# A change to a kernel

A Trainium2 kernel in Tile. Each change is traced through the code before it is run; then its result is given, and at the end why.

## The inputs

From the reference program:

~~~python
D_MODEL = 1024
BATCH = 1
SEQ = 1024
DEPTH = 1
DEC_BATCH = 8
DEC_SEQ = 1
PAST_LEN = 2048
PAGE_SIZE = 128
HEAD_DIM = 64
HEADS_PER_GROUP = 4
GROUPS = ((128, 1), (512, 4), (2048, 16))
N_GROUPS = len(GROUPS)
N_HEADS = HEADS_PER_GROUP * N_GROUPS
ATTN_WIDTH = N_HEADS * HEAD_DIM
ATTN_OUT_WIDTH = HEADS_PER_GROUP * HEAD_DIM
ROT_DIM = HEAD_DIM // 4
ROPE_THETA = 500000.0
C_CONV = D_MODEL
CONV_WIDTH = 31
D_FF = 2816
FFN_CONV_WIDTH = 3
EPS = 1e-6
NEG = -1e30
IN_WIDTH = 2 * C_CONV + 3 * ATTN_WIDTH + 2 * D_MODEL
SPLITS = (C_CONV, 2 * C_CONV, 2 * C_CONV + ATTN_WIDTH, 2 * C_CONV + 2 * ATTN_WIDTH,
          2 * C_CONV + 3 * ATTN_WIDTH, 2 * C_CONV + 3 * ATTN_WIDTH + D_MODEL)
kernel_name = 'hybrid_conformer_conv_dilated_swa_convffn_step'
_drawn_inputs = setup_inputs
def setup_inputs(seed: int = 0) -> dict:
    key = jax.random.key(seed)
    ks = iter(jax.random.split(key, 32))
    def nrm(shape, scale):
        return scale * jax.random.normal(next(ks), shape, jnp.float32)
    L = DEPTH
    w0, w1, w2 = GROUPS[0][0], GROUPS[1][0], GROUPS[2][0]
    kvs = lambda w: (L, DEC_BATCH, min(w, PAST_LEN), HEADS_PER_GROUP, HEAD_DIM)
    return {
        'x_prompt': nrm((BATCH, SEQ, D_MODEL), 1.0),
        'x_sample': nrm((DEC_BATCH, DEC_SEQ, D_MODEL), 1.0),
        'state_conv': nrm((L, DEC_BATCH, CONV_WIDTH - 1, C_CONV), 0.5),
        'cache_k_w128': nrm(kvs(w0), 1.0),
        'cache_v_w128': nrm(kvs(w0), 1.0),
        'cache_k_w512': nrm(kvs(w1), 1.0),
        'cache_v_w512': nrm(kvs(w1), 1.0),
        'cache_k_w2048': nrm(kvs(w2), 1.0),
        'cache_v_w2048': nrm(kvs(w2), 1.0),
        'state_ffn_conv': nrm((L, DEC_BATCH, FFN_CONV_WIDTH - 1, 2 * D_FF), 1.0),
        'g_mix': 1.0 + nrm((L, D_MODEL), 0.05),
        'w_in': nrm((L, D_MODEL, IN_WIDTH), D_MODEL ** -0.5),
        'w_dw': nrm((L, CONV_WIDTH, C_CONV), CONV_WIDTH ** -0.5),
        'b_dw': nrm((L, C_CONV), 0.02),
        'ln_g': 1.0 + nrm((L, C_CONV), 0.05),
        'ln_b': nrm((L, C_CONV), 0.02),
        'w_conv_out': nrm((L, C_CONV, D_MODEL), C_CONV ** -0.5),
        'w_attn_out': nrm((L, ATTN_OUT_WIDTH, D_MODEL), ATTN_OUT_WIDTH ** -0.5),
        'w_out': nrm((L, D_MODEL, D_MODEL), D_MODEL ** -0.5),
        'g_ffn': 1.0 + nrm((L, D_MODEL), 0.05),
        'w_up': nrm((L, D_MODEL, 2 * D_FF), D_MODEL ** -0.5),
        'w_fdw': nrm((L, FFN_CONV_WIDTH, 2 * D_FF), FFN_CONV_WIDTH ** -0.5),
        'b_fdw': nrm((L, 2 * D_FF), 0.02),
        'w_down': nrm((L, D_FF, D_MODEL), D_FF ** -0.5),
        'g_final': 1.0 + nrm((D_MODEL,), 0.05),
    }
def setup_inputs(seed=0):
    import zlib
    import numpy as np
    out = dict(_drawn_inputs(seed))
    spreads = {}
    factors = {'b_dw': 4.141, 'ln_g': 2.758, 'ln_b': 8.0, 'b_fdw': 4.031}
    for name, (base, spread) in spreads.items():
        noise = np.random.default_rng([zlib.crc32(name.encode()), seed]).standard_normal(out[name].shape)
        drawn = base * np.exp(spread * noise) if base else spread * noise
        out[name] = __import__('jax').numpy.asarray(drawn.astype(out[name].dtype))
    for name, factor in factors.items():
        out[name] = (out[name] * factor).astype(out[name].dtype)
    return out
~~~

## The kernel

This version passes the check below.

~~~python
from collections import deque
from contextlib import ExitStack
import numpy as np
import concourse.bass as bass
import concourse.tile as tile
from concourse import mybir
from concourse._compat import with_exitstack
F32 = mybir.dt.float32
F32R = mybir.dt.float32r
AF = mybir.ActivationFunctionType
ALU = mybir.AluOpType
AX = mybir.AxisListType
P = 128
DM = 1024
SEQ = 1024
NS = 8
T = SEQ + NS
NC3 = 3
CW = T // NC3
KB = DM // P
DFF = 2816
NPAIR = DFF // P
EPS = 1e-6
NEG = -1e30
DILS = (1, 4, 16)
WINS = (128, 512, 2048)
SLOT = 1056
NSLOT = 31
WB = 3
PSA = {"mm": 4, "s": 2, "t": 1, "o": 1}
PSB = {"s": 1, "t": 1}
FB = 3
GB = 4
LOW = 100000
EARLY = 300
TAPS = ((0, SEQ),)
HALF = 64
OW = 2 * HALF + 4
CHUNKS = ((0, 2), (2, 6), (6, 10), (10, 14), (14, 18), (18, 22))
@with_exitstack
def trunk_step(ctx: ExitStack, tc: tile.TileContext, A: dict):
    nc = tc.nc
    PS = bass.MemoryType.PSUM
    DR = bass.MemoryType.DRAM
    const = ctx.enter_context(tc.tile_pool(name="const", bufs=1))
    wp = ctx.enter_context(tc.tile_pool(name="wp", bufs=2))
    blk = ctx.enter_context(tc.tile_pool(name="blk", bufs=NSLOT))
    small = ctx.enter_context(tc.tile_pool(name="small", bufs=2))
    dram = ctx.enter_context(tc.tile_pool(name="dram", bufs=1, space=DR))
    psb = [tc.alloc_tile_pool(name="psa", bufs=1, space=PS)]
    ph = [tc.alloc_tile_pool(name="ph0", bufs=2)]
    def scratch(name, tag, w=4 * P):
        return ph[0].tile([P, w], F32, tag=tag, name=name)
    def slot(name, dt=F32, w=T):
        return blk.tile([P, SLOT], dt, tag="blk", name=name)[:, :w]
    psn = [PSA]
    def bank(name, tag="mm"):
        return psb[0].tile([P, 512], F32, tag=tag, name=name, bufs=psn[0][tag])
    def wide(name):
        return psb[0].tile([P, NC3, 512], F32, tag="wide", name=name, bufs=2)
    def half_wide(name):
        return psb[0].tile([P, 512], F32, tag="wide", name=name, bufs=2)
    def v3(ap):
        return ap.rearrange("p (a b) -> p a b", a=NC3)
    later = deque()
    def pump(n=1):
        for _ in range(n):
            if later:
                later.popleft()()
    def drain():
        while later:
            later.popleft()()
    def cs(c):
        return slice(c * CW, (c + 1) * CW)
    def load_const(name, shape):
        t = const.tile(list(shape), F32, name=f"c_{name}")
        nc.sync.dma_start(t, A[name])
        return t
    def low(n=LOW):
        return tc.high_priority(-n)
    cache_jobs = []
    n_weights = [0]
    def load_w(src, name):
        raw = wp.tile([P, 1024], F32, tag="raw", name=f"raw_{name}")
        d = nc.sync.dma_start(raw, src)
        hi = wp.tile([P, 1024], F32R, tag="hi", name=f"hi_{name}", bufs=WB)
        lo = wp.tile([P, 1024], F32R, tag="lo", name=f"lo_{name}", bufs=WB)
        with tc.high_priority(EARLY):
            nc.scalar.activation(hi, raw, AF.Copy)
            nc.vector.tensor_tensor(out=lo, in0=raw, in1=hi.bitcast(F32), op=ALU.subtract)
        n_weights[0] += 1
        if n_weights[0] % 5 == 0 and cache_jobs:
            dst, s = cache_jobs.pop(0)
            c = nc.sync.dma_start(dst, s)
            tc.add_manual_dep(
                c.ins, d.ins.name,
                mybir.DependencyInfo(mybir.DependencyClass.NoSync, mybir.DependencyReason.DATA),
                reason="paced copies",
            )
        return hi, lo
    def product(ps, w, off, xh, xl, c):
        n = len(xh)
        for k in range(n):
            wh = w[0][:, (off + k) * P:(off + k + 1) * P]
            wl = w[1][:, (off + k) * P:(off + k + 1) * P]
            nc.tensor.matmul(ps[:, :CW], wh, xh[k][:, cs(c)], start=(k == 0), stop=False)
            nc.tensor.matmul(ps[:, :CW], wh, xl[k][:, cs(c)], start=False, stop=False)
            nc.tensor.matmul(ps[:, :CW], wl, xh[k][:, cs(c)], start=False, stop=(k == n - 1))
    def mm_blocks(jobs, xh, xl):
        for c in range(NC3):
            for w, off, name, evac in jobs:
                ps = bank(f"{name}_{c}")
                product(ps, w, off, xh, xl, c)
                evac(c, ps[:, :CW])
                pump(1 + len(later) // 10)
    def mm_wide(jobs, xh, xl, order):
        tiles = [wide(name) for _, _, name, _ in jobs]
        for j, c in order:
            w, off, _, evac = jobs[j]
            product(tiles[j][:, c, :], w, off, xh, xl, c)
            if c == NC3 - 1:
                evac(tiles[j][:, :, :CW])
    ONE = ((0, 0), (0, 1), (0, 2))
    TWO = ((0, 0), (1, 0), (0, 1), (1, 1), (0, 2), (1, 2))
    def split(src, hi, lo):
        nc.scalar.activation(hi, src, AF.Copy)
        nc.vector.tensor_tensor(out=lo, in0=src, in1=hi.bitcast(F32), op=ALU.subtract)
    ident = load_const("ident", [P, P])
    onesm = load_const("onesm", [P, P])
    mean_col = const.tile([P, 1], F32, name="mean_col")
    nc.vector.memset(mean_col, 1.0 / DM)
    TOFF = (0, 128, 216)
    ALL = (0, 1, 2)
    def token_mean(s_tile, groups, name):
        ps = bank(f"tm_{name}", "t")
        j = 0
        for c in groups:
            for off in TOFF:
                o = c * CW + off
                nc.tensor.matmul(ps[:, j:j + 1], s_tile[:, o:o + P], mean_col, start=True, stop=True)
                j += 1
        return ps[:, :j]
    def token_rstd(ps, name):
        n = ps.shape[-1]
        t = small.tile([P, 4, 9], F32, tag="rs", name=f"rs_{name}")
        v, y, r, u = (t[:, i, :n] for i in range(4))
        nc.vector.tensor_scalar(v, ps, 1.0, EPS, ALU.mult, ALU.add)
        nc.scalar.activation(y, v, AF.Sqrt)
        nc.vector.reciprocal(r, y)
        nc.vector.tensor_tensor(out=u, in0=r, in1=r, op=ALU.mult)
        nc.vector.tensor_tensor(out=u, in0=u, in1=v, op=ALU.mult)
        nc.vector.tensor_scalar(u, u, -0.5, 1.5, ALU.mult, ALU.add)
        nc.vector.tensor_tensor(out=r, in0=r, in1=u, op=ALU.mult)
        return r
    def spread(r, name):
        d = scratch(f"diag_{name}", "sm", 3 * P).rearrange("p (a b) -> p a b", a=3)
        nc.vector.tensor_tensor(
            out=d,
            in0=ident.unsqueeze(1).broadcast_to([P, 3, P]),
            in1=r.unsqueeze(2).broadcast_to([P, 3, P]),
            op=ALU.mult,
        )
        ps = bank(f"sp_{name}", "s")
        for j, off in enumerate(TOFF):
            nc.tensor.matmul(ps[:, off:off + P], onesm, d[:, j, :], start=True, stop=True)
        return ps[:, :CW]
    def add_square(s, x, sl, first, name):
        n = sl.stop - sl.start
        if first:
            nc.scalar.activation(s[:, sl], x[:, sl], AF.Square)
            return
        if n == CW:
            q = scratch(f"sq_{name}", "pr", CW)
        else:
            q = scratch(f"sq_{name}", "ca", T)
        nc.scalar.activation(q, x[:, sl], AF.Square)
        nc.vector.tensor_tensor(out=s[:, sl], in0=s[:, sl], in1=q, op=ALU.add)
    pv = load_const("pvec", [P, 7, KB])
    G_MIX, G_FFN, G_FIN, B_DW, LN_G, LN_B = range(6)
    def rms_apply(blocks, c, s, gi, outs_h, outs_l, name):
        rps = spread(token_rstd(token_mean(s, (c,), f"{name}{c}"), f"{name}{c}"), f"{name}{c}")
        for k in range(KB):
            t = scratch(f"nrm_{name}{k}{c}", "pk", CW)
            nc.vector.scalar_tensor_tensor(t, blocks[k][:, cs(c)], pv[:, gi, k:k + 1], rps, ALU.mult, ALU.mult)
            split(t, outs_h[k][:, cs(c)], outs_l[k][:, cs(c)])
    x_in = A["xT"]
    xs = [slot(f"x{k}") for k in range(KB)]
    for c in range(NC3):
        for k in range(KB):
            eng = (nc.sync, nc.scalar, nc.gpsimd)[k % 3] if c == 0 else nc.sync
            eng.dma_start(xs[k][:, cs(c)], x_in[k][:, cs(c)])
    hh = [slot(f"hh{k}", F32R) for k in range(KB)]
    hl = [slot(f"hl{k}", F32R) for k in range(KB)]
    s1 = slot("s1")
    for c in range(NC3):
        for k in range(KB):
            add_square(s1, xs[k], cs(c), k == 0, f"n1{k}{c}")
        rms_apply(xs, c, s1, G_MIX, hh, hl, "n1")
    wdw = load_const("w_dw", [P, KB, 31])
    wfd = load_const("w_fdw", [P, 2 * NPAIR, 3])
    bfd = load_const("b_fdw", [P, 2 * NPAIR])
    mask_b = load_const("mask_band", [P, 2 * P])
    mask_d = load_const("mask_diag", [P, P])
    sel = load_const("sel", [2 * NS, NS])
    hsum = const.tile([P, KB, NS], F32, name="hsum")
    for i in range(2):
        t = slot(f"hist{i}", F32, 960).rearrange("p (k b t) -> p k b t", k=4, b=NS)
        nc.sync.dma_start(t, A["conv_hist"][:, i * 960:(i + 1) * 960].rearrange("p (k b t) -> p k b t", k=4, b=NS))
        with low():
            for k in range(4):
                nc.vector.tensor_tensor(out=t[:, k], in0=t[:, k],
                                        in1=wdw[:, 4 * i + k, 0:30].unsqueeze(1).broadcast_to([P, NS, 30]), op=ALU.mult)
            nc.vector.tensor_reduce(out=hsum[:, 4 * i:4 * i + 4, :], in_=t, op=ALU.add, axis=AX.X)
    rope_c, rope_s = slot("rope_c"), slot("rope_s")
    nc.sync.dma_start(rope_c, A["rope"][0])
    nc.sync.dma_start(rope_s, A["rope"][1])
    def rows_copy(dst, src, b0, b1, lead):
        s = src[b0:b1, lead:].rearrange("b (p f) -> p b f", p=P)
        d = dst[b0:b1].rearrange("b (p f) -> p b f", p=P)
        return d, s
    for w in WINS:
        step = {128: 8, 512: 4, 2048: 1}[w]
        for kv in "kv":
            for b in range(0, NS, step):
                cache_jobs.append(rows_copy(A[f"o_{kv}{w}"], A[f"cache_{kv}{w}"], b, b + step, 256))
    cache_jobs.append(rows_copy(A["o_convs"], A["state_conv"], 0, NS, DM))
    cache_jobs.append(rows_copy(A["o_ffns"], A["state_ffn"], 0, NS, 2 * DFF))
    u_dram = [dram.tile([P, T], F32, name=f"u_dram{k}") for k in range(KB)]
    c_dram = [dram.tile([P, T], F32, name=f"c_dram{k}") for k in range(KB)]
    w_in = A["w_in"]
    def in_jobs(*jobs):
        mm_blocks([(load_w(w_in[o], name), 0, name, ev) for o, name, ev in jobs], hh, hl)
    def glu(j):
        sg = slot(f"sg{j}")
        u = slot(f"u{j}")
        def ev_gate(c, ps):
            nc.scalar.activation(sg[:, cs(c)], ps, AF.Sigmoid)
        def ev_lin(c, ps):
            nc.vector.tensor_tensor(out=u[:, cs(c)], in0=ps, in1=sg[:, cs(c)], op=ALU.mult)
        if j == 0:
            in_jobs((8 + j, f"ag{j}", ev_gate), (j, f"al{j}", ev_lin))
        else:
            in_jobs((8 + j, f"ag{j}", ev_gate))
            in_jobs((j, f"al{j}", ev_lin))
        nc.gpsimd.dma_start(u_dram[j], u)
        nc.gpsimd.dma_start(A["o_u"][j], u[:, SEQ - 30:T])
    def conv_wide(j):
        w = wdw[:, j, :]
        u = scratch(f"cu{j}", "cu", T)
        nc.gpsimd.dma_start(u, u_dram[j])
        acc = scratch(f"ca{j}", "ca", T)
        nc.gpsimd.tensor_scalar(acc[:, :SEQ], u[:, :SEQ], w[:, 30:31], pv[:, B_DW, j:j + 1], ALU.mult, ALU.add)
        for d in range(1, 31):
            for a, b in TAPS:
                lo_, hi_ = max(a, d), b
                nc.vector.scalar_tensor_tensor(
                    acc[:, lo_:hi_], u[:, lo_ - d:hi_ - d], w[:, 30 - d:31 - d], acc[:, lo_:hi_], ALU.mult, ALU.add)
        r = small.tile([P, NS], F32, tag="hr", name=f"hr{j}")
        nc.vector.scalar_tensor_tensor(r, u[:, SEQ:T], w[:, 30:31], hsum[:, j, :], ALU.mult, ALU.add)
        nc.vector.tensor_scalar(acc[:, SEQ:T], r, pv[:, B_DW, j:j + 1], None, ALU.add)
        nc.gpsimd.dma_start(c_dram[j], acc)
    for j in range(KB):
        glu(j)
        with low():
            conv_wide(j)
    def perm(ap, g):
        return ap[:, :SEQ].rearrange("p (m r) -> p r m", r=DILS[g])
    def major(ap, g):
        return ap[:, :SEQ].rearrange("p (r m) -> p r m", r=DILS[g])
    def rope(t, g, name):
        p = slot(f"{name}p")
        nc.vector.stream_shuffle(p, t, [i ^ 8 for i in range(32)])
        nc.vector.tensor_tensor(out=t, in0=t, in1=rope_c, op=ALU.mult)
        nc.vector.tensor_tensor(out=p, in0=p, in1=rope_s, op=ALU.mult)
        if g == 0:
            nc.vector.tensor_tensor(out=t, in0=t, in1=p, op=ALU.add)
            return t
        r = slot(f"{name}r")
        if True:
            nc.vector.tensor_tensor(out=major(r, g), in0=perm(t, g), in1=perm(p, g), op=ALU.add)
            nc.vector.tensor_tensor(out=r[:, SEQ:T], in0=t[:, SEQ:T], in1=p[:, SEQ:T], op=ALU.add)
        return r
    def copy_to(t, scale):
        def ev(c, ps):
            nc.scalar.activation(t[:, cs(c)], ps, AF.Copy, scale=scale)
        return ev
    o_dram = [[dram.tile([SEQ, OW], F32, name=f"o_dram{g}{p}") for p in range(2)] for g in range(3)]
    ss_dram = [dram.tile([2 * NS, 3, P + 1], F32, name=f"ss_dram{p}") for p in range(2)]
    vn_dram = [dram.tile([NS, 3, P], F32, name=f"vn_dram{p}") for p in range(2)]
    def write_kv(t, g, p, kv):
        if g == 0:
            nc.gpsimd.dma_start(A[f"o_{kv}p128"][p], t[:, SEQ - P:SEQ])
        elif g == 1:
            nc.gpsimd.dma_start(A[f"o_{kv}p512"][p], t[:, :SEQ].rearrange("p (r m) -> p r m", r=4)[:, :, P:])
        else:
            nc.gpsimd.dma_start(A[f"o_{kv}p2048"][p], t[:, :SEQ])
        nc.gpsimd.dma_start(A[f"o_{kv}new"][2 * g + p], t[:, SEQ:T])
    def attention_unit(g, p):
        b = 2 * g + p
        qt, kt, vt = slot(f"q{b}t"), slot(f"k{b}t"), slot(f"vt{b}")
        in_jobs((16 + b, f"q{b}", copy_to(qt, 0.125)))
        q = rope(qt, g, f"q{b}")
        in_jobs((22 + b, f"k{b}", copy_to(kt, 1.0)))
        k = rope(kt, g, f"k{b}")
        write_kv(k, g, p, "k")
        in_jobs((28 + b, f"v{b}", copy_to(vt, 1.0)))
        if g:
            vr = slot(f"vr{b}")
            nc.vector.tensor_copy(major(vr, g), perm(vt, g))
            nc.vector.tensor_copy(vr[:, SEQ:T], vt[:, SEQ:T])
            vt = vr
        write_kv(vt, g, p, "v")
        v = slot(f"vk{b}", F32, SEQ).rearrange("p (i c) -> p i c", c=P)
        ot = slot(f"ot{b}", F32, 8 * OW).rearrange("p (i c) -> p i c", c=OW)
        def values():
            for half in range(2):
                ps = bank(f"vtr{b}{half}", "t")
                for i in range(4):
                    o = (half * 4 + i) * P
                    nc.tensor.transpose(ps[:, i * P:(i + 1) * P], vt[:, o:o + P], ident)
                nc.scalar.activation(v[:, half * 4:half * 4 + 4, :], ps.rearrange("p (i c) -> p i c", c=P), AF.Copy)
            ps = bank(f"vnt{b}", "t")
            nc.tensor.transpose(ps[:NS, :P], vt[:, SEQ:T], ident)
            vn = small.tile([NS, P], F32, tag="vn", name=f"vn{b}", bufs=1)
            nc.vector.tensor_copy(vn, ps[:NS, :P])
            nc.gpsimd.dma_start(vn_dram[p][:, g, :], vn)
        def keys(i):
            prev = (g == 0 and i > 0) or (g == 1 and i % 2 == 1)
            return (2 * P if prev else P), ((i - 1) * P if prev else i * P), prev
        probs, turned = {}, {}
        def scores(i):
            nk, k0, prev = keys(i)
            mask = mask_d if g == 2 else (mask_b if prev else mask_b[:, P:])
            sm = scratch(f"sm{b}{i}", "sm").rearrange("p (h k) -> p h k", h=2)
            mx = ot[:, i, 2 * HALF:2 * HALF + 2]
            den = ot[:, i, 2 * HALF + 2:2 * HALF + 4]
            for h in range(2):
                sps = bank(f"s{b}{i}{h}", "s")
                hs = slice(h * HALF, (h + 1) * HALF)
                nc.tensor.matmul(sps[:, :nk], q[hs, i * P:(i + 1) * P], k[hs, k0:k0 + nk], start=True, stop=True)
                nc.vector.tensor_tensor_reduce(
                    out=sm[:, h, :nk], in0=sps[:, :nk], in1=mask, scale=1.0, scalar=-3e38,
                    op0=ALU.add, op1=ALU.max, accum_out=mx[:, h:h + 1])
            nm = small.tile([P, 2], F32, tag="nm", name=f"nm{b}{i}")
            nc.vector.tensor_scalar(nm, mx, -1.0, None, ALU.mult)
            probs[i] = scratch(f"pr{b}{i}", "pr").rearrange("p (h k) -> p h k", h=2)
            for h in range(2):
                nc.scalar.activation(probs[i][:, h, :nk], sm[:, h, :nk], AF.Exp, bias=nm[:, h:h + 1],
                                     accum_out=den[:, h:h + 1])
        def turn(i):
            nk = keys(i)[0]
            tps = bank(f"pt{b}{i}", "t")
            for h in range(2):
                for kb in range(nk // P):
                    o = h * nk + kb * P
                    nc.tensor.transpose(tps[:, o:o + P], probs[i][:, h, kb * P:(kb + 1) * P], ident)
            turned[i] = scratch(f"pk{b}{i}", "pk")
            nc.scalar.activation(turned[i][:, :2 * nk], tps[:, :2 * nk], AF.Copy)
        def weigh(i):
            nk, k0, _ = keys(i)
            ops = bank(f"o{b}{i}", "o")
            for h in range(2):
                for kb in range(nk // P):
                    o = h * nk + kb * P
                    nc.tensor.matmul(ops[:, h * P:(h + 1) * P], turned[i][:, o:o + P], v[:, k0 // P + kb, :],
                                     start=(kb == 0), stop=(kb == nk // P - 1))
            nc.vector.tensor_copy(
                ot[:, i, :2 * HALF].rearrange("p (h d) -> p h d", h=2),
                ops[:, :6 * HALF].rearrange("p (h x) -> p h x", h=2)[:, :, :HALF])
        def step(t):
            if 0 <= t - 2:
                weigh(t - 2)
            if 0 <= t - 1 < 8:
                turn(t - 1)
            if t < 8:
                scores(t)
        def store():
            if g == 0:
                nc.gpsimd.dma_start(o_dram[g][p].rearrange("(i t) c -> t i c", t=P), ot)
            elif g == 1:
                nc.gpsimd.dma_start(
                    o_dram[g][p].rearrange("(b j r) c -> j r b c", j=P, r=4),
                    ot.rearrange("p (r b) c -> p r b c", b=2))
            else:
                dst = o_dram[g][p].rearrange("(m t a) c -> a m t c", m=HALF, a=2)
                for a in range(2):
                    nc.gpsimd.dma_start(dst[a], ot[a * HALF:(a + 1) * HALF])
        def sample_scores():
            kc = slot(f"kc{b}", F32, NS * (P + 1)).rearrange("p (b j) -> p b j", b=NS)
            nc.sync.dma_start(kc[:, :, :P], A["kT"][b].rearrange("p (b j) -> p b j", b=NS))
            nc.vector.tensor_copy(kc[:, :, P:P + 1], k[:, SEQ:T].unsqueeze(2))
            qb = small.tile([P, 2 * NS * (NS + 1)], F32, tag="qb", name=f"qb{b}", bufs=1)
            nc.gpsimd.memset(qb, 0.0)
            qv = qb.rearrange("p (b x) -> p b x", x=2 * NS + 2)
            for h in range(2):
                hs = slice(h * HALF, (h + 1) * HALF)
                nc.vector.tensor_copy(qv[hs, :, h:h + 1], q[hs, SEQ:T].unsqueeze(2))
            def products():
                sps = bank(f"ss{b}", "o")
                for i in range(NS):
                    nc.tensor.matmul(sps[:2 * NS, :P + 1], qb[:, i * 2 * NS:(i + 1) * 2 * NS], kc[:, i, :],
                                     start=(i == 0), stop=(i == NS - 1))
                sc = small.tile([2 * NS, P + 1], F32, tag="sc", name=f"sc{b}", bufs=1)
                nc.vector.tensor_copy(sc, sps[:2 * NS, :P + 1])
                nc.gpsimd.dma_start(ss_dram[p][:, g, :], sc)
            return products
        later.append(values)
        for t in range(10):
            later.append(lambda t=t: step(t))
            if t == 1:
                later.append(lambda: later.insert(3, sample_scores()))
        later.append(store)
    oh, ol = [], []
    def combine(p):
        oT_h = slot(f"oTh{p}", F32R)
        oT_l = slot(f"oTl{p}", F32R)
        parts = []
        for g in range(3):
            o2 = slot(f"o2{g}{p}", F32, 8 * OW).rearrange("p (i c) -> p i c", c=OW)
            nc.gpsimd.dma_start(o2, o_dram[g][p].rearrange("(i t) c -> t i c", t=P))
            parts.append(o2)
        st = small.tile([P, 8, 8, 2], F32, tag="cmb", name=f"cmb{p}", bufs=1)
        mxs = [o[:, :, 2 * HALF:2 * HALF + 2] for o in parts]
        dens = [o[:, :, 2 * HALF + 2:2 * HALF + 4] for o in parts]
        m, f, den, t = st[:, 0], [st[:, 1 + g] for g in range(3)], st[:, 4], st[:, 5]
        nc.vector.tensor_tensor(out=m, in0=mxs[0], in1=mxs[1], op=ALU.max)
        nc.vector.tensor_tensor(out=m, in0=m, in1=mxs[2], op=ALU.max)
        for g in range(3):
            nc.vector.tensor_tensor(out=f[g], in0=mxs[g], in1=m, op=ALU.subtract)
        nc.scalar.activation(st[:, 1:4], st[:, 1:4], AF.Exp)
        nc.vector.tensor_tensor(out=den, in0=f[0], in1=dens[0], op=ALU.mult)
        for g in (1, 2):
            nc.vector.tensor_tensor(out=t, in0=f[g], in1=dens[g], op=ALU.mult)
            nc.vector.tensor_tensor(out=den, in0=den, in1=t, op=ALU.add)
        nc.vector.reciprocal(den, den)
        os_ = []
        for g in range(3):
            nc.vector.tensor_tensor(out=f[g], in0=f[g], in1=den, op=ALU.mult)
            o = parts[g][:, :, :2 * HALF].rearrange("p i (h d) -> p i h d", h=2)
            nc.vector.tensor_tensor(out=o, in0=o, in1=f[g].unsqueeze(3).broadcast_to([P, 8, 2, HALF]), op=ALU.mult)
            os_.append(parts[g][:, :, :2 * HALF])
        nc.vector.tensor_tensor(out=os_[0], in0=os_[0], in1=os_[1], op=ALU.add)
        nc.vector.tensor_tensor(out=os_[0], in0=os_[0], in1=os_[2], op=ALU.add)
        for half in range(2):
            ps = bank(f"otr{p}{half}", "t")
            for i in range(4):
                nc.tensor.transpose(ps[:, i * P:(i + 1) * P], os_[0][:, half * 4 + i, :], ident)
            sl = slice(half * 512, half * 512 + 512)
            split(ps, oT_h[:, sl], oT_l[:, sl])
        vcs = []
        for g in range(3):
            vc = slot(f"vc{g}{p}", F32, NS * P)
            nc.sync.dma_start(vc.rearrange("p (b c) -> p b c", b=NS), A["vC"][2 * g + p].rearrange("b j c -> j b c"))
            vcs.append(vc)
        ssp = scratch(f"ss{p}", "pr", 3 * (P + 1))[:2 * NS].rearrange("p (g j) -> p g j", g=3)
        vnp = scratch(f"vn{p}", "pk", 3 * P)[:NS].rearrange("p (g j) -> p g j", g=3)
        nc.gpsimd.dma_start(ssp, ss_dram[p])
        nc.gpsimd.dma_start(vnp, vn_dram[p])
        sst = small.tile([2 * NS, 4], F32, tag="sst", name=f"sst{p}")
        nc.vector.tensor_reduce(out=sst[:, 0:1], in_=ssp, op=ALU.max, axis=AX.XY, negate=True)
        nc.scalar.activation(ssp, ssp, AF.Exp, bias=sst[:, 0:1], accum_out=sst[:, 1:2])
        nc.vector.reciprocal(sst[:, 2:3], sst[:, 1:2])
        nc.vector.tensor_scalar(ssp, ssp, sst[:, 2:3], None, ALU.mult)
        ps = bank(f"spt{p}", "t")
        for g in range(3):
            nc.tensor.transpose(ps[:, g * 2 * NS:(g + 1) * 2 * NS], ssp[:, g, :P], ident[:2 * NS, :2 * NS])
        pT = small.tile([P, 3, 2 * NS], F32, tag="spT", name=f"spT{p}")
        nc.vector.tensor_copy(pT, ps[:, :6 * NS].rearrange("p (g c) -> p g c", g=3))
        dg = small.tile([2 * NS, 3, 2 * NS], F32, tag="sdg", name=f"sdg{p}")
        for g in range(3):
            nc.vector.tensor_scalar(dg[:, g, :], ident[:2 * NS, :2 * NS], ssp[:, g, P:P + 1], None, ALU.mult)
        ps = bank(f"sdd{p}", "t")
        nc.tensor.matmul(ps[:NS, :6 * NS], sel, dg.rearrange("p g c -> p (g c)"), start=True, stop=True)
        dd = small.tile([NS, 3, 2 * NS], F32, tag="sdd", name=f"sddt{p}")
        nc.vector.tensor_copy(dd, ps[:NS, :6 * NS].rearrange("p (g c) -> p g c", g=3))
        ps = bank(f"so{p}", "o")
        for g in range(3):
            nc.tensor.matmul(ps[:, :2 * NS], vnp[:, g, :], dd[:, g, :], start=(g == 0), stop=False)
        for g in range(3):
            for i in range(NS):
                nc.tensor.matmul(ps[:, 2 * i:2 * i + 2], vcs[g][:, i * P:(i + 1) * P], pT[:, g, 2 * i:2 * i + 2],
                                 start=False, stop=(g == 2 and i == NS - 1))
        so = small.tile([P, NS], F32, tag="so", name=f"sot{p}")
        pv2 = ps[:, :2 * NS].rearrange("p (b h) -> p b h", h=2)
        for h in range(2):
            hs = slice(h * HALF, (h + 1) * HALF)
            nc.vector.tensor_copy(so[hs].unsqueeze(2), pv2[hs, :, h:h + 1])
        split(so, oT_h[:, SEQ:T], oT_l[:, SEQ:T])
        oh.append(oT_h)
        ol.append(oT_l)
    for g in range(3):
        for p in range(2):
            attention_unit(g, p)
    for p in range(2):
        later.extend([lambda: None, lambda: None, lambda p=p: combine(p)])
    sa_dram = [dram.tile([P, T], F32, name=f"sa_dram{k}") for k in range(KB)]
    mb_dram = [dram.tile([P, T], F32, name=f"mb_dram{k}") for k in range(KB)]
    sb_dram = [dram.tile([P, T], F32, name=f"sb_dram{k}") for k in range(KB)]
    def sig_to(t):
        def ev(c, ps):
            nc.scalar.activation(t[:, cs(c)], ps, AF.Sigmoid)
        return ev
    def times(t):
        def ev(c, ps):
            nc.vector.tensor_tensor(out=t[:, cs(c)], in0=ps, in1=t[:, cs(c)], op=ALU.mult)
        return ev
    for j in range(KB):
        sa = slot(f"sa{j}")
        in_jobs((34 + j, f"ga{j}", sig_to(sa)))
        nc.gpsimd.dma_start(sa_dram[j], sa)
    mus = scratch("mus", "ln", T)
    for k in range(KB):
        if k == 0:
            nc.gpsimd.dma_start(mus, c_dram[0])
            continue
        ct = scratch(f"cl{k}", "cu", T)
        nc.gpsimd.dma_start(ct, c_dram[k])
        nc.vector.tensor_tensor(out=mus, in0=mus, in1=ct, op=ALU.add)
    mu = small.tile([P, 9], F32, tag="mu", name="mu")
    nc.vector.tensor_copy(mu, token_mean(mus, ALL, "lm"))
    mub = scratch("mub", "ln", T)
    for c in ALL:
        nc.scalar.activation(mub[:, cs(c)], spread(mu[:, 3 * c:3 * c + 3], f"lm{c}"), AF.Copy)
    vs = scratch("vs", "ln", T)
    def centred(k, name):
        d = scratch(f"{name}{k}", "cu", T)
        nc.gpsimd.dma_start(d, c_dram[k])
        nc.vector.tensor_tensor(out=d, in0=d, in1=mub, op=ALU.subtract)
        return d
    for k in range(KB):
        add_square(vs, centred(k, "dv"), slice(0, T), k == 0, f"lv{k}")
    rl = token_rstd(token_mean(vs, ALL, "lv"), "lv")
    rb = scratch("rb", "ln", T)
    for c in ALL:
        nc.scalar.activation(rb[:, cs(c)], spread(rl[:, 3 * c:3 * c + 3], f"lv{c}"), AF.Copy)
    drain()
    sh, sl_ = [], []
    def normalized(k):
        d = centred(k, "dn")
        nc.vector.tensor_tensor(out=d, in0=d, in1=rb, op=ALU.mult)
        nc.scalar.activation(d, d, AF.Silu, scale=pv[:, LN_G, k:k + 1], bias=pv[:, LN_B, k:k + 1])
        a, b = slot(f"sh{k}", F32R), slot(f"sl{k}", F32R)
        split(d, a, b)
        sh.append(a)
        sl_.append(b)
    for j in range(KB):
        if j == 6:
            for k in range(4):
                normalized(k)
        sb = slot(f"sb{j}")
        in_jobs((42 + j, f"gb{j}", sig_to(sb)))
        nc.gpsimd.dma_start(sb_dram[j], sb)
    for jj in range(2):
        wa = load_w(A["w_attn"][:, jj * 1024:(jj + 1) * 1024], f"wat{jj}")
        for j in range(4 * jj, 4 * jj + 4):
            sb = slot(f"sbr{j}")
            nc.gpsimd.dma_start(sb, sb_dram[j])
            mm_blocks([(wa, (j % 4) * 2, f"ob{j}", times(sb))], oh, ol)
            nc.gpsimd.dma_start(mb_dram[j], sb)
            if j < 4:
                normalized(4 + j)
    ph[0].release()
    ph[0] = ctx.enter_context(tc.tile_pool(name="ph1", bufs=2))
    mh, ml = [], []
    for j in range(KB):
        sa = slot(f"sar{j}")
        nc.gpsimd.dma_start(sa, sa_dram[j])
        mb = slot(f"mbr{j}")
        nc.gpsimd.dma_start(mb, mb_dram[j])
        a, b = slot(f"mh{j}", F32R), slot(f"ml{j}", F32R)
        mm_blocks([(load_w(A["w_conv_out"][j], f"wco{j}"), 0, f"oa{j}", times(sa))], sh, sl_)
        nc.vector.tensor_tensor(out=mb, in0=mb, in1=sa, op=ALU.add)
        split(mb, a, b)
        mh.append(a)
        ml.append(b)
    psb[0].release()
    psn[0] = PSB
    psb[0] = ctx.enter_context(tc.tile_pool(name="psc", bufs=1, space=PS, reuse_waits="tile"))
    x1 = [slot(f"xr{j}") for j in range(KB)]
    def add_to(t):
        def ev(ps):
            nc.vector.tensor_tensor(out=v3(t), in0=ps, in1=v3(t), op=ALU.add)
        return ev
    s2 = slot("s2")
    def out_job(j):
        nc.sync.dma_start(x1[j], x_in[j])
        return load_w(A["w_out"][j], f"wo{j}"), 0, f"xo{j}", add_to(x1[j])
    END = range(KB - 3, KB)
    for j in range(KB - 3):
        mm_wide([out_job(j)], mh, ml, ONE)
        for c in ALL:
            add_square(s2, x1[j], cs(c), j == 0, f"n2{j}{c}")
    last = [out_job(j) for j in END]
    h2h = [slot(f"h2h{k}", F32R) for k in range(KB)]
    h2l = [slot(f"h2l{k}", F32R) for k in range(KB)]
    for c in range(NC3):
        ps = wide(f"xo_{c}")
        for i, j in enumerate(END):
            w, off, _, _ = last[i]
            product(ps[:, i, :], w, off, mh, ml, c)
            nc.vector.tensor_tensor(out=x1[j][:, cs(c)], in0=ps[:, i, :CW], in1=x1[j][:, cs(c)], op=ALU.add)
            add_square(s2, x1[j], cs(c), False, f"n2{j}{c}")
        rms_apply(x1, c, s2, G_FFN, h2h, h2l, "n2")
    NO = 2 * NPAIR
    fst = slot("fst", F32, NO * 2 * NS).rearrange("p (o r b) -> p o r b", r=2, b=NS)
    nc.sync.dma_start(fst, A["ffn_hist"].rearrange("p (o r b) -> p o r b", r=2, b=NS))
    fz = slot("fz", F32, NO * (2 * NS + 2))
    fpre = fz[:, :NO * NS].rearrange("p (o b) -> p o b", b=NS)
    zt = fz[:, NO * NS:].rearrange("p (o b) -> p o b", b=NS + 2)
    shp = [P, NO, NS]
    for r in range(2):
        nc.vector.tensor_tensor(out=fst[:, :, r, :], in0=fst[:, :, r, :],
                                in1=wfd[:, :, r:r + 1].broadcast_to(shp), op=ALU.mult)
    nc.vector.tensor_tensor(out=fpre, in0=fst[:, :, 0, :], in1=fst[:, :, 1, :], op=ALU.add)
    nc.vector.tensor_tensor(out=fpre, in0=fpre, in1=bfd.unsqueeze(2).broadcast_to(shp), op=ALU.add)
    def up_job(o, name):
        acc = ph[0].tile([P, T + 2], F32, tag="fa", name=f"{name}c", bufs=FB)
        nc.gpsimd.memset(acc[:, T:T + 2], 0.0)
        def ev(z):
            nc.scalar.activation(v3(acc[:, :T]), z, AF.Identity, scale=wfd[:, o, 2:3], bias=bfd[:, o:o + 1])
            for d, r in ((1, 1), (2, 0)):
                b = v3(acc[:, d:d + T])
                nc.vector.scalar_tensor_tensor(b, z, wfd[:, o, r:r + 1], b, ALU.mult, ALU.add)
            e = z[:, NC3 - 1, :]
            nc.vector.scalar_tensor_tensor(acc[:, SEQ:T], e[:, CW - NS:], wfd[:, o, 2:3], fpre[:, o, :], ALU.mult, ALU.add)
            nc.vector.tensor_copy(zt[:, o, :], e[:, CW - NS - 2:])
        return (load_w(A["w_up"][o], name), 0, name, ev), acc[:, :T]
    gh, gl = [None] * NPAIR, [None] * NPAIR
    def up_pair(j):
        jg, ga = up_job(j, f"ug{j}")
        jv, va = up_job(NPAIR + j, f"uv{j}")
        for jobs in ([jg, jv],) if j == 0 else ([jg], [jv]):
            mm_wide(jobs, h2h, h2l, TWO if j == 0 else ONE)
        nc.scalar.activation(ga, ga, AF.Silu)
        nc.vector.tensor_tensor(out=va, in0=va, in1=ga, op=ALU.mult)
        gh[j] = slot(f"gh{j}", F32R)
        gl[j] = ph[0].tile([P, T], F32R, tag="gl", name=f"gl{j}", bufs=GB) if GB > (j + 2) % 4 else slot(f"gl{j}", F32R)
        split(va, gh[j], gl[j])
    def down_jobs(ci):
        a, b = CHUNKS[ci]
        nk = b - a
        per = 8 // nk
        for oo in range(KB // per):
            base = a * DM + oo * 1024
            w = load_w(A["w_down"][:, base:base + 1024], f"wd{ci}{oo}")
            for o in range(oo * per, oo * per + per):
                yield w, (o % per) * nk, f"dn{ci}{o}", add_to(x1[o])
    def down(ci):
        a, b = CHUNKS[ci]
        for job in down_jobs(ci):
            mm_wide([job], gh[a:b], gl[a:b], ONE)
    for j in range(*CHUNKS[0]):
        up_pair(j)
    for ci in range(1, len(CHUNKS)):
        a, b = CHUNKS[ci]
        up_pair(a)
        down(ci - 1)
        for j in range(a + 1, b):
            up_pair(j)
    nc.gpsimd.dma_start(A["o_zt"], zt)
    s3 = slot("s3")
    a, b = CHUNKS[-1]
    jobs = down_jobs(len(CHUNKS) - 1)
    for o in range(4):
        mm_wide([next(jobs)], gh[a:b], gl[a:b], ONE)
        for c in ALL:
            add_square(s3, x1[o], cs(c), o == 0, f"n3{o}{c}")
    jobs = list(jobs)
    for c in range(NC3):
        for o in range(4, KB):
            ps = half_wide(f"dl{o}{c}")
            w, off, _, _ = jobs[o - 4]
            product(ps, w, off, gh[a:b], gl[a:b], c)
            xk = x1[o][:, cs(c)]
            nc.vector.tensor_tensor(out=xk, in0=ps[:, :CW], in1=xk, op=ALU.add)
            add_square(s3, x1[o], cs(c), False, f"n3{o}{c}")
        rps = spread(token_rstd(token_mean(s3, (c,), f"n3{c}"), f"n3{c}"), f"n3{c}")
        for k in range(KB):
            xk = x1[k][:, cs(c)]
            nc.vector.scalar_tensor_tensor(xk, xk, pv[:, G_FIN, k:k + 1], rps, ALU.mult, ALU.mult)
            nc.sync.dma_start(A["o_y"][k][:, cs(c)], xk)
    for dst, s in cache_jobs:
        nc.sync.dma_start(dst, s)
_OUTS = {
    "o_y": (KB, P, T), "o_u": (KB, P, 30 + NS), "o_convs": (NS, 29 * DM),
    "o_kp128": (2, P, P), "o_vp128": (2, P, P),
    "o_kp512": (2, P, 4, P), "o_vp512": (2, P, 4, P),
    "o_kp2048": (2, P, SEQ), "o_vp2048": (2, P, SEQ),
    "o_knew": (6, P, NS), "o_vnew": (6, P, NS),
    "o_k128": (NS, 127 * 256), "o_v128": (NS, 127 * 256),
    "o_k512": (NS, 511 * 256), "o_v512": (NS, 511 * 256),
    "o_k2048": (NS, 2047 * 256), "o_v2048": (NS, 2047 * 256),
    "o_zt": (P, 2 * NPAIR, NS + 2), "o_ffns": (NS, 2 * DFF),
}
def _chan(v, n):
    return v.reshape(n, P).T
def _tiles(w):
    k, o = w.shape
    return w.reshape(k // P, P, o // P, P).transpose(2, 1, 0, 3).reshape(o // P, P, k)
def _constants():
    half = 8
    inv = np.float32(500000.0) ** (-np.arange(half, dtype=np.float32) / np.float32(half))
    pos = np.concatenate([np.arange(SEQ), np.full(NS, 2048)]).astype(np.float32)
    ang = (inv[:, None] * pos[None, :]).astype(np.float32)
    c = np.ones((P, T), np.float32)
    s = np.zeros((P, T), np.float32)
    for h in (0, HALF):
        c[h:h + 8] = c[h + 8:h + 16] = np.cos(ang)
        s[h:h + 8] = -np.sin(ang)
        s[h + 8:h + 16] = np.sin(ang)
    i = np.arange(P)
    neg = np.float32(NEG)
    prev = np.where(i[None, :] >= i[:, None], np.float32(0), neg)
    own = np.where(i[None, :] <= i[:, None], np.float32(0), neg)
    diag = np.where((i[None, :] <= i[:, None]) & (i[None, :] // HALF == i[:, None] // HALF), np.float32(0), neg)
    sel = (np.arange(2 * NS)[:, None] // 2 == np.arange(NS)[None, :]).astype(np.float32)
    return {
        "rope": np.stack([c, s]), "mask_band": np.concatenate([prev, own], 1).astype(np.float32),
        "mask_diag": diag.astype(np.float32), "sel": sel,
        "ident": np.eye(P, dtype=np.float32), "onesm": np.ones((P, P), np.float32),
    }
def _layout(i):
    a = _constants()
    x = np.concatenate([i["x_prompt"][0], i["x_sample"][:, 0]], 0)
    a["xT"] = x.T.reshape(KB, P, T)
    a["pvec"] = np.stack([_chan(v, KB) for v in (
        i["g_mix"][0], i["g_ffn"][0], i["g_final"], i["b_dw"][0], i["ln_g"][0], i["ln_b"][0], i["ln_b"][0])], 1)
    a["w_dw"] = i["w_dw"][0].T.reshape(KB, P, 31).transpose(1, 0, 2)
    a["w_fdw"] = i["w_fdw"][0].T.reshape(2 * NPAIR, P, 3).transpose(1, 0, 2)
    a["b_fdw"] = _chan(i["b_fdw"][0], 2 * NPAIR)
    st = i["state_conv"][0]
    a["conv_hist"] = st.transpose(2, 0, 1).reshape(KB, P, NS * 30).transpose(1, 0, 2).reshape(P, KB * NS * 30)
    a["state_conv"] = st.reshape(NS, 30 * DM)
    sf = i["state_ffn_conv"][0]
    a["ffn_hist"] = sf.transpose(2, 1, 0).reshape(2 * NPAIR, P, 2 * NS).transpose(1, 0, 2).reshape(P, 2 * NPAIR * 2 * NS)
    a["state_ffn"] = sf.reshape(NS, 4 * DFF)
    a["w_in"] = _tiles(i["w_in"][0])
    a["w_conv_out"] = _tiles(i["w_conv_out"][0])
    a["w_out"] = _tiles(i["w_out"][0])
    a["w_up"] = _tiles(i["w_up"][0])
    a["w_attn"] = _tiles(i["w_attn_out"][0]).transpose(1, 0, 2).reshape(P, KB * 2 * P)
    wd = i["w_down"][0].reshape(NPAIR, P, KB, P)
    a["w_down"] = np.concatenate(
        [wd[s:e].transpose(1, 2, 0, 3).reshape(P, (e - s) * DM) for s, e in CHUNKS], 1)
    kT, vC = [], []
    for w, d in zip(WINS, DILS):
        k = i[f"cache_k_w{w}"][0]
        v = i[f"cache_v_w{w}"][0]
        a[f"cache_k{w}"] = k.reshape(NS, w * 256)
        a[f"cache_v{w}"] = v.reshape(NS, w * 256)
        ks = k[:, ::d].reshape(NS, P, 2, P)
        kT.append(ks.transpose(2, 3, 0, 1).reshape(2, P, NS * P))
        vC.append(v[:, ::d].reshape(NS, P, 2, P).transpose(2, 0, 1, 3))
    a["kT"] = np.concatenate(kT, 0)
    a["vC"] = np.concatenate(vC, 0)
    return {k: np.ascontiguousarray(v) for k, v in a.items()}
def _results(r):
    y = r["o_y"].reshape(DM, T).T
    out = [y[None, :SEQ], y[SEQ:, None]]
    u = r["o_u"].reshape(DM, 30 + NS).T
    out.append(u[None, None, :30])
    out.append(np.concatenate([r["o_convs"].reshape(NS, 29, DM), u[30:, None]], 1)[None])
    for g, w in enumerate(WINS):
        prm, smp = [], []
        for kv in "kv":
            t = r[f"o_{kv}p{w}"].reshape(2 * P, -1)
            n = t.shape[1]
            d = DILS[g]
            t = t.reshape(2 * P, d, n // d).transpose(2, 1, 0).reshape(n, 4, 64)
            prm.append(t[None, None])
            new = r[f"o_{kv}new"][2 * g:2 * g + 2].reshape(2 * P, NS).T.reshape(NS, 1, 4, 64)
            smp.append(np.concatenate([r[f"o_{kv}{w}"].reshape(NS, w - 1, 4, 64), new], 1)[None])
        out += prm + smp
    z = r["o_zt"].transpose(1, 0, 2).reshape(2 * DFF, NS + 2).T
    out.append(z[None, None, :2])
    out.append(np.stack([r["o_ffns"].reshape(NS, 2 * DFF), z[2:]], 1)[None])
    return tuple(np.ascontiguousarray(o) for o in out)
def kernel(**inputs):
    import concourse.bacc as _bacc
    from concourse.bass_utils import run_bass_kernel_spmd as _run
    arrays = _layout({k: np.asarray(v) for k, v in inputs.items()})
    nc = _bacc.Bacc("TRN2", target_bir_lowering=False, num_devices=1)
    args = {}
    for name, a in arrays.items():
        args[name] = nc.dram_tensor(name, a.shape, mybir.dt.from_np(a.dtype), kind="ExternalInput").ap()
    for name, shape in _OUTS.items():
        args[name] = nc.dram_tensor(name, shape, F32, kind="ExternalOutput").ap()
    with tile.TileContext(nc, schedule_with_timeline_sim=True) as tc:
        trunk_step(tc, args)
    r = _run(nc, [arrays], core_ids=[0])
    return _results(r.results[0])
~~~

## The check

Each version is built for the chip and then run in the instruction-level simulator with its race detector on. The run must end, and the outputs must be finite and agree with the reference within bounds. A version can fail by a data race, a semaphore race, a deadlock, NaN or inf, wrong values, a read of memory that it has not written, or a refusal by the build. The simulator fills memory that was never written with NaN and refuses most reads of bytes that still belong to an earlier tile. Tile gives a tile its slot at its first write; tiles of one tag take their slots in the order in which the code first writes them, while other ready work may be reordered; a deadlock over slots is found when the kernel is built.

## Change 1, to the kernel above

~~~diff
--- before.py
+++ after.py
@@ -33,6 +33,7 @@
 GB = 4
 LOW = 100000
 EARLY = 300
+WIDE_MEANS = 2
 TAPS = ((0, SEQ),)
 HALF = 64
 OW = 2 * HALF + 4
@@ -125,10 +126,12 @@
     def split(src, hi, lo):
         nc.scalar.activation(hi, src, AF.Copy)
         nc.vector.tensor_tensor(out=lo, in0=src, in1=hi.bitcast(F32), op=ALU.subtract)
-    ident = load_const("ident", [P, P])
-    onesm = load_const("onesm", [P, P])
     mean_col = const.tile([P, 1], F32, name="mean_col")
     nc.vector.memset(mean_col, 1.0 / DM)
+    eps_col = const.tile([P, 1], F32, name="eps_col")
+    nc.vector.memset(eps_col, EPS)
+    meanm = const.tile([P, P], F32, name="meanm")
+    nc.vector.memset(meanm, 1.0 / DM)
     TOFF = (0, 128, 216)
     ALL = (0, 1, 2)
     def token_mean(s_tile, groups, name):
@@ -140,18 +143,17 @@
                 nc.tensor.matmul(ps[:, j:j + 1], s_tile[:, o:o + P], mean_col, start=True, stop=True)
                 j += 1
         return ps[:, :j]
+    def rsqrt(ps, tmp):
+        y, r, u = tmp
+        nc.scalar.activation(y, ps, AF.Sqrt, bias=eps_col)
+        nc.vector.reciprocal(r, y)
+        nc.vector.scalar_tensor_tensor(u, r, -0.5, r, ALU.mult, ALU.mult)
+        nc.vector.scalar_tensor_tensor(y, ps, EPS, u, ALU.add, ALU.mult)
+        nc.vector.scalar_tensor_tensor(r, y, 1.5, r, ALU.add, ALU.mult)
+        return r
     def token_rstd(ps, name):
-        n = ps.shape[-1]
-        t = small.tile([P, 4, 9], F32, tag="rs", name=f"rs_{name}")
-        v, y, r, u = (t[:, i, :n] for i in range(4))
-        nc.vector.tensor_scalar(v, ps, 1.0, EPS, ALU.mult, ALU.add)
-        nc.scalar.activation(y, v, AF.Sqrt)
-        nc.vector.reciprocal(r, y)
-        nc.vector.tensor_tensor(out=u, in0=r, in1=r, op=ALU.mult)
-        nc.vector.tensor_tensor(out=u, in0=u, in1=v, op=ALU.mult)
-        nc.vector.tensor_scalar(u, u, -0.5, 1.5, ALU.mult, ALU.add)
-        nc.vector.tensor_tensor(out=r, in0=r, in1=u, op=ALU.mult)
-        return r
+        t = small.tile([P, 3, 9], F32, tag="rs", name=f"rs_{name}")
+        return rsqrt(ps, [t[:, i, :ps.shape[-1]] for i in range(3)])
     def spread(r, name):
         d = scratch(f"diag_{name}", "sm", 3 * P).rearrange("p (a b) -> p a b", a=3)
         nc.vector.tensor_tensor(
@@ -175,27 +177,50 @@
             q = scratch(f"sq_{name}", "ca", T)
         nc.scalar.activation(q, x[:, sl], AF.Square)
         nc.vector.tensor_tensor(out=s[:, sl], in0=s[:, sl], in1=q, op=ALU.add)
-    pv = load_const("pvec", [P, 7, KB])
-    G_MIX, G_FFN, G_FIN, B_DW, LN_G, LN_B = range(6)
     def rms_apply(blocks, c, s, gi, outs_h, outs_l, name):
         rps = spread(token_rstd(token_mean(s, (c,), f"{name}{c}"), f"{name}{c}"), f"{name}{c}")
+        rms_rows(blocks, c, rps, gi, outs_h, outs_l, name)
+    def rms_rows(blocks, c, rps, gi, outs_h, outs_l, name):
         for k in range(KB):
             t = scratch(f"nrm_{name}{k}{c}", "pk", CW)
             nc.vector.scalar_tensor_tensor(t, blocks[k][:, cs(c)], pv[:, gi, k:k + 1], rps, ALU.mult, ALU.mult)
             split(t, outs_h[k][:, cs(c)], outs_l[k][:, cs(c)])
     x_in = A["xT"]
+    w_in = A["w_in"]
     xs = [slot(f"x{k}") for k in range(KB)]
-    for c in range(NC3):
+    def load_x(c, engines):
         for k in range(KB):
-            eng = (nc.sync, nc.scalar, nc.gpsimd)[k % 3] if c == 0 else nc.sync
-            eng.dma_start(xs[k][:, cs(c)], x_in[k][:, cs(c)])
+            engines[k % len(engines)].dma_start(xs[k][:, cs(c)], x_in[k][:, cs(c)])
+    warm = const.tile([P, 1], F32, name="warm")
+    nc.scalar.activation(warm, mean_col, AF.Sqrt)
+    load_x(0, (nc.sync, nc.scalar))
+    ident = load_const("ident", [P, P])
+    onesm = load_const("onesm", [P, P])
+    pv = load_const("pvec", [P, 7, KB])
+    G_MIX, G_FFN, G_FIN, B_DW, LN_G, LN_B = range(6)
     hh = [slot(f"hh{k}", F32R) for k in range(KB)]
     hl = [slot(f"hl{k}", F32R) for k in range(KB)]
+    first_w = []
     s1 = slot("s1")
     for c in range(NC3):
-        for k in range(KB):
-            add_square(s1, xs[k], cs(c), k == 0, f"n1{k}{c}")
-        rms_apply(xs, c, s1, G_MIX, hh, hl, "n1")
+        if c:
+            load_x(c, (nc.sync,))
+        if c < WIDE_MEANS:
+            ps = bank(f"mw_n1{c}", "s")
+            for k in range(KB):
+                tag, w = (("pr", CW), ("cu", T), ("ca", T))[k % 3]
+                sq = scratch(f"sq_n1{c}{k}", tag, w)[:, :CW]
+                nc.scalar.activation(sq, xs[k][:, cs(c)], AF.Square)
+                nc.tensor.matmul(ps[:, :CW], meanm, sq, start=(k == 0), stop=(k == KB - 1))
+            r = scratch(f"rw_n1{c}", "ln", T).rearrange("p (a b) -> p a b", a=3)
+            rms_rows(xs, c, rsqrt(ps[:, :CW], [r[:, i] for i in range(3)]), G_MIX, hh, hl, "n1")
+        else:
+            for k in range(KB):
+                add_square(s1, xs[k], cs(c), k == 0, f"n1{k}{c}")
+            rms_apply(xs, c, s1, G_MIX, hh, hl, "n1")
+        if c < 2:
+            for o, name in ((8, "ag0"), (0, "al0"))[:2] if c == 0 else ((9, "ag1"),):
+                first_w.append(load_w(w_in[o], name))
     wdw = load_const("w_dw", [P, KB, 31])
     wfd = load_const("w_fdw", [P, 2 * NPAIR, 3])
     bfd = load_const("b_fdw", [P, 2 * NPAIR])
@@ -203,17 +228,15 @@
     mask_d = load_const("mask_diag", [P, P])
     sel = load_const("sel", [2 * NS, NS])
     hsum = const.tile([P, KB, NS], F32, name="hsum")
-    for i in range(2):
-        t = slot(f"hist{i}", F32, 960).rearrange("p (k b t) -> p k b t", k=4, b=NS)
-        nc.sync.dma_start(t, A["conv_hist"][:, i * 960:(i + 1) * 960].rearrange("p (k b t) -> p k b t", k=4, b=NS))
-        with low():
-            for k in range(4):
-                nc.vector.tensor_tensor(out=t[:, k], in0=t[:, k],
-                                        in1=wdw[:, 4 * i + k, 0:30].unsqueeze(1).broadcast_to([P, NS, 30]), op=ALU.mult)
-            nc.vector.tensor_reduce(out=hsum[:, 4 * i:4 * i + 4, :], in_=t, op=ALU.add, axis=AX.X)
-    rope_c, rope_s = slot("rope_c"), slot("rope_s")
-    nc.sync.dma_start(rope_c, A["rope"][0])
-    nc.sync.dma_start(rope_s, A["rope"][1])
+    def history():
+        for i in range(2):
+            t = slot(f"hist{i}", F32, 960).rearrange("p (k b t) -> p k b t", k=4, b=NS)
+            nc.sync.dma_start(t, A["conv_hist"][:, i * 960:(i + 1) * 960].rearrange("p (k b t) -> p k b t", k=4, b=NS))
+            with low():
+                for k in range(4):
+                    nc.vector.tensor_tensor(out=t[:, k], in0=t[:, k],
+                                            in1=wdw[:, 4 * i + k, 0:30].unsqueeze(1).broadcast_to([P, NS, 30]), op=ALU.mult)
+                nc.vector.tensor_reduce(out=hsum[:, 4 * i:4 * i + 4, :], in_=t, op=ALU.add, axis=AX.X)
     def rows_copy(dst, src, b0, b1, lead):
         s = src[b0:b1, lead:].rearrange("b (p f) -> p b f", p=P)
         d = dst[b0:b1].rearrange("b (p f) -> p b f", p=P)
@@ -227,7 +250,6 @@
     cache_jobs.append(rows_copy(A["o_ffns"], A["state_ffn"], 0, NS, 2 * DFF))
     u_dram = [dram.tile([P, T], F32, name=f"u_dram{k}") for k in range(KB)]
     c_dram = [dram.tile([P, T], F32, name=f"c_dram{k}") for k in range(KB)]
-    w_in = A["w_in"]
     def in_jobs(*jobs):
         mm_blocks([(load_w(w_in[o], name), 0, name, ev) for o, name, ev in jobs], hh, hl)
     def glu(j):
@@ -237,13 +259,10 @@
             nc.scalar.activation(sg[:, cs(c)], ps, AF.Sigmoid)
         def ev_lin(c, ps):
             nc.vector.tensor_tensor(out=u[:, cs(c)], in0=ps, in1=sg[:, cs(c)], op=ALU.mult)
-        if j == 0:
-            in_jobs((8 + j, f"ag{j}", ev_gate), (j, f"al{j}", ev_lin))
-        else:
-            in_jobs((8 + j, f"ag{j}", ev_gate))
-            in_jobs((j, f"al{j}", ev_lin))
-        nc.gpsimd.dma_start(u_dram[j], u)
-        nc.gpsimd.dma_start(A["o_u"][j], u[:, SEQ - 30:T])
+        def store():
+            nc.gpsimd.dma_start(u_dram[j], u)
+            nc.gpsimd.dma_start(A["o_u"][j], u[:, SEQ - 30:T])
+        return ev_gate, ev_lin, store
     def conv_wide(j):
         w = wdw[:, j, :]
         u = scratch(f"cu{j}", "cu", T)
@@ -259,10 +278,24 @@
         nc.vector.scalar_tensor_tensor(r, u[:, SEQ:T], w[:, 30:31], hsum[:, j, :], ALU.mult, ALU.add)
         nc.vector.tensor_scalar(acc[:, SEQ:T], r, pv[:, B_DW, j:j + 1], None, ALU.add)
         nc.gpsimd.dma_start(c_dram[j], acc)
+    glus = [glu(0), glu(1)]
+    mm_blocks([(first_w[0], 0, "ag0", glus[0][0]), (first_w[1], 0, "al0", glus[0][1]),
+               (first_w[2], 0, "ag1", glus[1][0])], hh, hl)
     for j in range(KB):
-        glu(j)
+        if j > 1:
+            glus.append(glu(j))
+            in_jobs((8 + j, f"ag{j}", glus[j][0]))
+        if j > 0:
+            in_jobs((j, f"al{j}", glus[j][1]))
+        if j == 1:
+            history()
+        glus[j][2]()
         with low():
             conv_wide(j)
+        if j == 2:
+            rope_c, rope_s = slot("rope_c"), slot("rope_s")
+            nc.sync.dma_start(rope_c, A["rope"][0])
+            nc.sync.dma_start(rope_s, A["rope"][1])
     def perm(ap, g):
         return ap[:, :SEQ].rearrange("p (m r) -> p r m", r=DILS[g])
     def major(ap, g):
@@ -362,11 +395,10 @@
             for h in range(2):
                 for kb in range(nk // P):
                     o = h * nk + kb * P
-                    nc.tensor.matmul(ops[:, h * P:(h + 1) * P], turned[i][:, o:o + P], v[:, k0 // P + kb, :],
+                    nc.tensor.matmul(ops[:, h * HALF:(h + 1) * HALF], turned[i][:, o:o + P],
+                                     v[:, k0 // P + kb, h * HALF:(h + 1) * HALF],
                                      start=(kb == 0), stop=(kb == nk // P - 1))
-            nc.vector.tensor_copy(
-                ot[:, i, :2 * HALF].rearrange("p (h d) -> p h d", h=2),
-                ops[:, :6 * HALF].rearrange("p (h x) -> p h x", h=2)[:, :, :HALF])
+            nc.vector.tensor_copy(ot[:, i, :2 * HALF], ops[:, :2 * HALF])
         def step(t):
             if 0 <= t - 2:
                 weigh(t - 2)
~~~

### Trace

1. The diff, in order.
 - A constant `WIDE_MEANS = 2` appears.
 - The loads of `ident` and `onesm` move down. `eps_col` [128,1] and `meanm` [128,128] are added to `const`.
 - `token_rstd` becomes `rsqrt` over three rows instead of four, tag `rs`.
 - `pv` moves down. `rms_apply` is cut in two, giving `rms_rows`.
 - The first normalisation uses `meanm` matmuls into tag `s` for c = 0 and 1, scratch tags `pr`, `cu`, `ca`, `ln`, and loads three weights early into `first_w`. `warm` is added.
 - The `hsum` computation becomes a function `history()`. The rope loads move.
 - `w_in` moves up. `glu` now returns evacuators and a store. A new loop runs them, calling `history()` at j == 1 and the rope loads at j == 2.
 - `weigh` multiplies only 64 columns of `v` per head.

2. Constants: who writes each before its first read? `eps_col` and `meanm` get `nc.vector.memset` directly after their tile lines. `mean_col` is written before `warm` reads it. `ident` and `onesm` are loaded before the loop over c, and `spread` first runs at c = 2. `pv` and the `G_*` indices are closure names bound before the first `rms_rows` call. `w_in` is bound before `load_w(w_in[o], name)`. The growth in `const` is about 520 bytes per partition, and the `rs` tile shrinks. This closes.

3. Does `rsqrt` give the same number? y = sqrt(ps + EPS), r = 1/y, u = -0.5·r·r, y = (ps + EPS)·u = -0.5·v·r², r = (y + 1.5)·r. That is the old Newton step. Each vector instruction has at most one PSUM tensor input: `ps` is in0 and `u` is SBUF. The Trainium skill, page "PSUM — Partial Sum Buffer", states that limit as one, so the operands are legal. The ScalarE bias is a [128,1] operand, and ACTIVATE computes func(scale·in + bias). The value is right.

4. The wide mean at c = 0: eight matmuls, start at k = 0 and stop at k = 7, into `ps[:, :344]`, which is 1376 bytes and fits a 2 KiB bank. `meanm` holds 1/1024 everywhere, so each output partition holds the mean square of its token, already spread over partitions. The `ln` scratch has 1032 columns, split as 3 × 344, so `r[:, i]` matches `ps[:, :CW]`. Tag `sq` shapes: `pr` is 344 wide, `cu` and `ca` are 1032 sliced to 344. At k = 0, 3, 6 the tag is `pr`, with two buffers; the third tile waits for the matmul of k = 0, which precedes it. At c = 1 the same holds. At c = 2 the old path writes `s1[:, cs(2)]`, and `token_mean` for c = 2 reads offsets 688, 816 and 904 with 128 columns each, all inside 688..1031. The unwritten part of `s1` is not read.

5. The early weights: `first_w` holds ag0, al0 and ag1. Tags `hi` and `lo` have `WB` = 3 buffers, so three pairs fit at once, and the first use is the `mm_blocks` call after the norms. Tag `raw` has two buffers; the third load waits for the split of the first, which depends on no matmul. Could the fourth weight, al1, wait on something later than itself? It needs the slot of ag0, whose last matmul is in the `mm_blocks` call written earlier. No cycle. `mm_blocks` takes banks `mm` in turn; with c = 0 the order is ag0, al0, ag1, and `ev_lin` for al0 reads `sg0` written by ag0 just before. This closes.

6. Slots of tag `blk`, 31 in all: x 8, hh 8, hl 8, s1, then sg0, u0 and sg1 come to 28. u1 is written at j = 1, and hist0 and hist1 follow in code order. x and s1 are released after the norms, so room exists in any case.

7. `weigh`: `ops[:, 0:64]` for h = 0 and `ops[:, 64:128]` for h = 1, with `v[..., h*64:(h+1)*64]`. The old code took columns h·128 + h·64 onward, which is 0..63 of the first product and 64..127 of the second, so the same values are kept. The group for h = 0 finishes before the start of h = 1 clears the bank's bits; the clearing leaves data intact, per the same PSUM page, so both results survive. The copy covers 128 columns on both sides.

8. The moved history: does every reader of `hsum` still follow its writer? The reader is in `conv_wide(j)`: `nc.vector.scalar_tensor_tensor(r, u[:, SEQ:T], w[:, 30:31], hsum[:, j, :], ALU.mult, ALU.add)`. The only writer is `nc.vector.tensor_reduce(out=hsum[:, 4 * i:4 * i + 4, :], ...)`, formerly at setup, now inside `history()`.
 Trip j = 0: `if j > 1` and `if j > 0` are false, and `if j == 1` is false. Then `glus[0][2]()` stores u0 and `conv_wide(0)` is written out, reading `hsum[:, 0, :]`.
 Trip j = 1: al1 is issued, then `history()` writes `hsum[:, 0:4, :]` and `[:, 4:8, :]`, then `conv_wide(1)` reads index 1.
 Trip j = 7 reads index 7, already written. Only trip 0 reads before the write.

9. Could `low()` put `conv_wide(0)` after `history()` anyway? It lowers the priority only. Dependencies are taken in the order the code traces instructions, so the read of `hsum[:, 0, :]` at j = 0 is an earlier reader and the reduce at j = 1 must wait for it as write after read. `history()` is also under `low()`. Nothing makes the read follow the reduce; the tracked dependency points the opposite way. `hsum` is a fresh `const` tile with no memset or DMA, so its first access is this read, of 8 floats per partition that nobody wrote.

10. The rope loads at j == 2: the first reader is `rope` inside `attention_unit`, after the loop. `wdw`, loaded before the loop, precedes both its readers. These close.

11. Weighing. The wide mean and the 64-column products hold. The order of `conv_wide(0)` against `history()` does not: the read of `hsum[:, 0, :]` comes before any write on every schedule. If it were let through, NaN would travel by `acc[:, SEQ:T]` into `c_dram[0]` and the sample rows, but the first failure expected is the read of unwritten memory itself.

Verdict before the run: it reads memory that it has not written, or goes out of bounds (chance of passing: 3 in 100).

### Result

The version read memory that it had not written, or went out of bounds.

~~~text
RuntimeError: Attempt to read data for sbuf tensor hsum_364 (id: 104) accessed memory that's uninitialized
~~~

## Trying a fix

Steps 8 and 9 found this fault. The message's `hsum_364` is the `const` tile `hsum`; `conv_wide(0)` reads `hsum[:, 0, :]` in trip 0, while `history()` waits for `if j == 1`. The repair must place that call before `conv_wide(0)`.

~~~diff
--- before.py
+++ after.py
@@ -288,5 +288,5 @@
         if j > 0:
             in_jobs((j, f"al{j}", glus[j][1]))
-        if j == 1:
+        if j == 0:
             history()
         glus[j][2]()
~~~

`history()` now precedes every `conv_wide` call, so both reduces write `hsum` before index 0 is read, and its own input `wdw` is loaded earlier. In tag `blk`, x, hh, hl and s1 take 25 slots, sg0, u0 and sg1 make 28, and the two history tiles make 30 of 31, without waiting on a later release. The remaining risk is a fault elsewhere in the change that the stopped run hid; that looks small. Chance of passing: 92 in 100.

The patched version passed the check.

The patch cures the fault: in the simulator every `hsum` read now follows its write. The rest of the change, kept whole, passed along with it, but no run tested a hunk alone, and the patched version was not run on a chip. It gives up one trip of the delay that the change had given `history()`, which still comes after the first `mm_blocks` call. The printed code shows no second place to mend.

## Why change 1 failed

The rule that decides the case comes from the program order by which Tile tracks dependencies: a read traced before a write does not wait for that write; the write waits for the read. Before the change, the reduce stood at setup, ahead of every `conv_wide`.

A chip would give wrong results, though this was not run: `conv_wide(0)` would take whatever bytes lie there, so `acc[:, SEQ:T]` of block 0 and later sample results would be wrong.

The trace in hindsight. The forecast before the first run was right. Steps 8 and 9 decided it: step 8 runs the first trip by hand, and step 9 rules out a rescue by priority.

Step 9 has one loose claim: "`history()` is also under `low()`". Only the four multiplies and the reduce of each half are under `with low():`; the `slot` call and the `dma_start` are outside it, and so is the call `history()`. The finding does not depend on this. Step 4 calls `sq` a tag, but it is only a part of the tiles' names; the tags are `pr`, `cu` and `ca`, and the shapes given there are theirs.

The recounts hold: 28 slots in step 6, 344 columns or 1376 bytes and offsets 688, 816 and 904 in step 4, 520 bytes in step 2, and the old copy's offset of 192 for h = 1 in step 7.

The patched version keeps the wide means, early weights and 64-column products, so its pass settles those doubts in the simulator only.

To carry over. When a setup computation is moved into a function called on one trip of an unrolled loop, run the first trip by hand and check that the call stands in the code before the first read of what it writes; a lower priority on the reader does not repair the order.
